# A change to a kernel

A Trainium2 kernel in raw Bass. Each change is traced through the code before it is run; then its result is given, and at the end why.

## The inputs

From the reference program:

~~~python
D_MODEL = 1024
BATCH = 1
SEQ = 512
DEPTH = 2
N_EVEN = (DEPTH + 1) // 2
N_ODD = DEPTH // 2
EPS = 1e-6
GDN_HEADS = D_MODEL // 256
GDN_DK = 128
GDN_DV = 128
GDN_CONV = 4
GDN_CHUNK = 64
SB_HEADS = D_MODEL // 128
SB_DH = 64
SB_BLOCK = 128
RET_HEADS = D_MODEL // 256
RET_DK = 256
RET_DV = 512
RET_CHUNK = 128
ROPE_BASE = 10000.0
FFN_HIDDEN = ((8 * D_MODEL // 3 + 255) // 256) * 256
GDN_QK = GDN_HEADS * GDN_DK
GDN_VW = GDN_HEADS * GDN_DV
SB_W = SB_HEADS * SB_DH
HYB_SPLITS = (GDN_QK, GDN_QK, GDN_VW, GDN_VW, GDN_HEADS, GDN_HEADS, SB_W, SB_W, SB_W)
HYB_IN = sum(HYB_SPLITS)
CONV_CH = 2 * GDN_QK + GDN_VW
MIX_W = GDN_VW + SB_W
RET_QK = RET_HEADS * RET_DK
RET_VW = RET_HEADS * RET_DV
RET_SPLITS = (RET_QK, RET_QK, RET_VW, RET_VW)
RET_IN = sum(RET_SPLITS)
HEAD_DIM = 64
MOBA_HEADS = 8
MOBA_BLOCK = 256
MOBA_TOPK = 3
MOBA_QCHUNK = 16
DIFF_HEADS = 4
DIFF_HEAD_DIM = 64
DIL_HEADS = 8
DIL_CONFIGS = ((128, 1), (512, 4), (2048, 16))
DIL_BLOCK = 128
def setup_inputs(seed=0):
    out = dict(first_inputs(seed))
    for name, value in second_inputs(seed + 1).items():
        if name != "x":
            out[name + "_2"] = value
    return out
def setup_inputs(seed=0):
    import zlib
    import numpy as np
    out = dict(_drawn_inputs(seed))
    spreads = {}
    factors = {'sb_q_norm': 5.977,
     'sb_k_norm': 6.518,
     'even_norm1_2': 3.061,
     'diff_subln_2': 4.568,
     'odd_norm1_2': 8.0,
     'mla_q_norm_2': 8.0,
     'mla_kv_norm_2': 8.0,
     'ffn_norm_2': 2.99,
     'ffn_conv_b_2': 4.285}
    for name, (base, spread) in spreads.items():
        noise = np.random.default_rng([zlib.crc32(name.encode()), seed]).standard_normal(out[name].shape)
        drawn = base * np.exp(spread * noise) if base else spread * noise
        out[name] = __import__('jax').numpy.asarray(drawn.astype(out[name].dtype))
    for name, factor in factors.items():
        out[name] = (out[name] * factor).astype(out[name].dtype)
    return out
~~~

## The kernel

This version passes the check below. Parts that the changes do not touch are left out, as marked.

~~~python
from contextlib import ExitStack
import numpy as np
import concourse.bass as bass
from concourse import mybir
F32 = mybir.dt.float32
F32R = mybir.dt.float32r
ALU = mybir.AluOpType
ACT = mybir.ActivationFunctionType
P = 128
T = 512
NEG = -1.0e30
ADD, SUB, MUL, MAX, MIN = ALU.add, ALU.subtract, ALU.mult, ALU.max, ALU.min
# ... lines 13 to 49 left out
class Line:
    def __init__(self, who, e, events, sems):
        self.who, self.e, self.events, self.sems = who, e, events, sems
        self.n, self.passed, self.table = {}, {}, None
    def up(self, signal, *event, by=1):
        sem = SHARED.get(signal, signal)
        self.n[sem] = self.n.get(sem, 0) + by
        if self.sems is None:
            assert self.events.setdefault(signal, (self.who, {}))[0] == self.who, signal
            assert event not in self.events[signal][1], (signal, event)
            self.events[signal][1][event] = self.n[sem]
            return None, by
        return self.sems[sem], by
# ... lines 63 to 65 left out
    def dma(self, signal, *event):
        return self.up(signal, *event, by=16)
    def wait_ge(self, signal, *event):
        if self.sems is None:
            return
        sem, count = SHARED.get(signal, signal), self.events[signal][1][event]
        if self.passed.get(sem, 0) < count:
            self.passed[sem] = count
            self.e.wait_ge(self.sems[sem], count)
class Memory:
    def __init__(self, nc, ctx, dram):
        self.nc, self.dram = nc, dram
# ... lines 78 to 97 left out
        self.sacc = sb("sacc", T)
        self.rs = sb("rs", T)
        self.crow = sb("tmp", 2 * T)
        self.tmp = [self.crow[:, i * T:(i + 1) * T] for i in range(2)]
# ... lines 102 to 104 left out
        self.ps = [ctx.enter_context(nc.psum_tensor(f"ps{i}", [P, T], F32)) for i in range(8)]
        self.plan = slab_order()
        self.at = {(name, j): n for n, (name, j, _) in enumerate(self.plan)}
# ... lines 108 to 110 left out
    def k(self, name):
        i = CONST.index(name)
        return self.cst[:, i * P:(i + 1) * P]
    def col(self, name, i=0, n=1):
        return self.cols[:, COLS[name] + i:COLS[name] + i + n]
    def xc(self, n):
        return self.x[:, n * T:(n + 1) * T]
# ... lines 118 to 123 left out
    def f(self, at, n=T):
# ... lines 125 to 132 left out
def sp_slab(e, s, m, n):
# ... lines 134 to 141 left out
    e.dma_start(m.raw[i][:, 0:size], m.dram[name][j]).then_inc(*s.dma(f"raw{i}", n))
def act_slab(e, s, m, n):
# ... lines 144 to 149 left out
    e.activation(m.whi[n % 2][:, 0:size], m.raw[m.slot[n]][:, 0:size], ACT.Copy).then_inc(*s.up("whi", n))
# ... lines 151 to 159 left out
def mm(e, out, l, r, start=True, stop=True):
    return e.matmul(out, l, r, start=start, stop=stop, skip_group_check=True)
# ... lines 162 to 182 left out
def table(e, s, func):
    if func in (ACT.Exp, ACT.Ln) and s.table != "natural_log_exp_and_others":
        s.table = "natural_log_exp_and_others"
        e.preload_act_table_set(s.table)
    elif func in (ACT.Silu, ACT.Gelu, ACT.Sigmoid):
        s.table = str(func)
    return func
# ... lines 190 to 192 left out
def next_gain(m, st, n):
    return m.col(NEXT[st], n) if st in NEXT else m.acol[:, n:n + 1]
FOLDED = ("s1", "even", "c0", "odd")
def act_x(e, s, m, st, n):
    x = m.xc(n)
    if st is None:
        s.wait_ge(f"x_in{n}", n)
    else:
        s.wait_ge("x", st, n)
    if n == 0:
        e.activation(m.sacc[:, :], x, ACT.Square).then_inc(*s.up("sq", st, n))
    else:
        if n > 2:
            s.wait_ge("sacc", st, n - 2)
        e.activation(m.tmp[(n + 1) % 2], x, ACT.Square).then_inc(*s.up("sq", st, n))
    if st in NEXT or st in MODULATED:
        if st in MODULATED:
            s.wait_ge("acol", MODULATED[st], 1)
        e.activation(m.h(n)[0], x, ACT.Copy, scale=next_gain(m, st, n)).then_inc(*s.up("h_hi", st, n))
def pool_x(e, s, m, st, n):
    if 0 < n < (8 if st in FOLDED else 6):
        s.wait_ge("sq", st, n)
        if n > 1:
            s.wait_ge("sacc", st, n - 1)
        e.tensor_tensor(m.sacc[:, :], m.sacc[:, :], m.tmp[(n + 1) % 2], ADD).then_inc(*s.up("sacc", st, n))
def dve_x(e, s, m, st, n):
    if st in NEXT or st in MODULATED:
# ... lines 220 to 222 left out
        e.scalar_tensor_tensor(out=lo, in0=m.xc(n), scalar=next_gain(m, st, n), in1=hi.bitcast(F32), op0=MUL, op1=SUB).then_inc(*s.up("h_lo", st, n))
def pe_squares(e, s, m, st, bank):
    if st in FOLDED:
        s.wait_ge("sacc", st, 7)
        mm(e, m.ps[bank][:, :], m.k("ones"), m.sacc[:, :]).then_inc(*s.up("squares", st))
        return
    s.wait_ge("sacc", st, 5)
    mm(e, m.ps[bank][:, :], m.k("ones"), m.sacc[:, :], True, False)
    s.wait_ge("sq", st, 6)
    mm(e, m.ps[bank][:, :], m.k("ones"), m.tmp[1], False, False)
    s.wait_ge("sq", st, 7)
    mm(e, m.ps[bank][:, :], m.k("ones"), m.tmp[0], False, True).then_inc(*s.up("squares", st))
def pe_squares_by_token(e, s, m, st, bank):
    for c in range(4):
        t = mm(e, m.ps[bank][:, c:c + 1], m.sacc[:, c * P:(c + 1) * P], m.k("ones")[:, 0:1])
    t.then_inc(*s.up("squares_tok", st))
def act_rsqrt(e, s, m, out, ps, scale, signal, *event):
    e.activation(out, ps, table(e, s, ACT.Ln), scale=scale, bias=m.eps[:, 0:1]).then_inc(*s.up(signal + "_ln", *event))
    s.wait_ge(signal + "_ln", *event)
    e.activation(out, out, table(e, s, ACT.Exp), scale=-0.5).then_inc(*s.up(signal, *event))
def act_rs(e, s, m, st, bank):
    table(e, s, ACT.Ln)
    s.wait_ge("squares", st)
    act_rsqrt(e, s, m, m.rs[:, :], m.ps[bank][:, :], 1.0 / 1024, "rs", st)
def act_rs_by_token(e, s, m, st, bank):
    s.wait_ge("squares_tok", st)
    act_rsqrt(e, s, m, m.acol[:, 12:16], m.ps[bank][:, 0:4], 1.0 / 1024, "rcol", st)
def dve_gain(e, s, m, gain):
    at, a = MOD[gain], m.acol[:, 0:8]
    s.wait_ge("mod", *MOD_ALL[gain])
    e.tensor_scalar(a, m.mod[:, at + 8:at + 16], 1.0, None, ADD).then_inc(*s.up("acol", gain, 0))
# ... lines 254 to 256 left out
def dve_shift_sums(e, s, m, st, n):
    at = MOD[MODULATED[st]]
# ... lines 259 to 261 left out
    for k in range(8):
        if k:
            s.wait_ge("ada_k", "shift", st, k - 1)
            t = e.scalar_tensor_tensor(out=a, in0=w[:, k, :], scalar=m.mod[:, at + k:at + k + 1], in1=a, op0=MUL, op1=ADD)
# ... lines 266 to 268 left out
def pe_first_slab(e, s, m, st, n):
    s.wait_ge("wlo", n)
    hi, lo = m.w(n)
    for k in range(8):
        if k == 3:
            s.wait_ge("x", st, 7)
            pe_squares(e, s, m, st, 3)
# ... lines 276 to 289 left out
def dve_norm(e, s, m, st):
    gain = MODULATED[st]
    at, c = MOD[gain], m.acol[:, 8:10]
# ... lines 293 to 295 left out
    s.wait_ge("rs", st)
    for n in range(9):
        if n < 8:
            if n >= 6:
                s.wait_ge("h_lo_pool" if n % 2 else "h_hi", gain, n - 6)
            e.scalar_tensor_tensor(out=slot(n), in0=m.xc(n), scalar=m.acol[:, n:n + 1], in1=m.rs[:, :], op0=MUL, op1=MUL).then_inc(*s.up("normed", gain, n))
        if n and (n - 1) % 2 == 0:
            hi, lo = m.h(n - 1)
            s.wait_ge("h_hi", gain, n - 1)
            e.scalar_tensor_tensor(out=lo, in0=slot(n - 1), scalar=m.mod[:, at + n - 1:at + n], in1=hi.bitcast(F32), op0=ADD, op1=SUB).then_inc(*s.up("h_lo", gain, n - 1))
def act_norm(e, s, m, st, first):
    gain = MODULATED[st]
    at = MOD[gain]
# ... lines 309 to 328 left out
def pe_ada(e, s, m, acc, n, bank, key, done="ada_k"):
    s.wait_ge(done, *key, 7)
    for c in range(n):
        t = mm(e, m.ps[bank][:, c:c + 1], m.ada[acc][:, c * P:(c + 1) * P], m.k("ones")[:, 0:1])
    t.then_inc(*s.up("ada_sum", *key))
def dve_ada_bias(e, s, m, col, n, bank, signal, key):
    s.wait_ge(signal, *key)
    e.tensor_tensor(m.mod[:, col:col + n], m.ps[bank][:, 0:n], m.col("adab", col, n), ADD).then_inc(*s.up("mod", *key))
# ... lines 337 to 349 left out
    at = (12 + n % 4) * T
    return m.Rf[:, at:at + tiles * T]
def first_row(m, i):
    at = 2048 + 256 * (i % 2)
    return m.E[:, at:at + 256]
def sp_start(e, s, m):
    for n in range(4, 8):
        e.dma_start(m.xc(n), m.dram["x"][n]).then_inc(*s.dma(f"x_in{n}", n))
    for j in FIRST:
        if j == 1:
            sp_slab(e, s, m, 0)
        e.dma_start(first_slab(m, j), m.dram["ada0"][j]).then_inc(*s.dma(f"first{j}"))
    sp_slab(e, s, m, 1)
def act_start(e, s, m):
    e.dma_start(m.cols[:, :], m.dram["cols"]).then_inc(*s.dma("cols"))
    for n in range(4):
        e.dma_start(m.xc(n), m.dram["x"][n]).then_inc(*s.dma(f"x_in{n}", n))
    s.wait_ge("cols")
    s.wait_ge("eps")
    e.activation(m.csil[:, :], m.col("c", 0, 8), table(e, s, ACT.Silu)).then_inc(*s.up("csil"))
    for i, n in enumerate(FIRST_X):
# ... lines 371 to 373 left out
        e.activation(m.tmp[(i + 1) % 2] if i else m.sacc[:, :], m.xc(n), ACT.Square).then_inc(*s.up("sq", None, i))
        if i == 6:
            for c in range(2):
                s.wait_ge("silu_mm", c)
                e.activation(silu_row(m)[:, c * T:(c + 1) * T], m.ps[c][:, :], ACT.Copy).then_inc(*s.up("silu_row", c))
    act_row(e, s, m, 0)
    act_rs(e, s, m, None, 7)
# ... lines 381 to 385 left out
def act_row(e, s, m, i):
# ... lines 387 to 389 left out
    e.activation(first_row(m, i), m.ps[2 + i % 2][:, 0:256], ACT.Copy).then_inc(*s.up("mod_row", i))
def act_start_norm(e, s, m, i):
# ... lines 392 to 394 left out
    for n in (2 * i, 2 * i + 1):
        hi, x = m.h(n)[0], first_x(m, n)
        a, b = m.acol[:, n:n + 1], m.mod[:, n:n + 1]
        e.activation(hi, x, ACT.Identity, scale=a, bias=b).then_inc(*s.up("h_hi", "nm0", n))
        if n >= 4:
            s.wait_ge("h_lo", "nm0", n - 4)
        e.activation(norm_slot(m, "nm0", n), x, ACT.Identity, scale=a, bias=b).then_inc(*s.up("h_sum", "nm0", n))
def dve_start(e, s, m):
    for n in range(1, 8):
        s.wait_ge("sq", None, n)
        if n > 1:
            s.wait_ge("first_sum", n - 1)
        e.tensor_tensor(m.sacc[:, :], m.sacc[:, :], m.tmp[(n + 1) % 2], ADD).then_inc(*s.up("first_sum", n))
# ... lines 408 to 421 left out
def dve_start_scale(e, s, m, i):
    at, a = 2 * i, m.acol[:, 2 * i:2 * i + 2]
    scale, shift = m.mod[:, 8 + at:10 + at], m.mod[:, at:at + 2]
    s.wait_ge(f"first{4 + i}")
    s.wait_ge("silu_row", 1)
    for c in range(2):
        w = first_slab(m, 4 + i)[:, 1024 * c:1024 * c + 1024]
        e.tensor_tensor_reduce(out=w, in0=w, in1=silu_row(m), scale=1.0, scalar=0.0, op0=MUL, op1=ADD,
                               accum_out=m.mod[:, 8 + at + c:9 + at + c]).then_inc(*s.up("first_dot", i, c))
    s.wait_ge("first_dot", i, 1)
    e.tensor_tensor(scale, scale, m.col("adab", 8 + at, 2), ADD).then_inc(*s.up("mod", "first", i))
    s.wait_ge("mod", "first", i)
    e.scalar_tensor_tensor(out=a, in0=scale, scalar=1.0, in1=m.col("nm0", at, 2), op0=ADD, op1=MUL).then_inc(*s.up("acol", "nm0", i))
    s.wait_ge("mod_turn", i)
    e.tensor_tensor(shift, m.ps[5 + i % 2][:, 0:2], m.col("adab", at, 2), ADD).then_inc(*s.up("mod", "shift", i))
def dve_start_x(e, s, m, i):
# ... lines 438 to 440 left out
    s.wait_ge("rs", None)
    if i >= 2:
        s.wait_ge("h_sum", "nm0", 2 * i - 3)
    e.tensor_tensor(two(first_x(m, 2 * i, 2)), two(m.x[:, 2 * i * T:(2 * i + 2) * T]), m.rs[:, :].unsqueeze(1).to_broadcast([P, 2, T]), MUL).then_inc(*s.up("normed", "nm0", i))
# ... lines 445 to 449 left out
def pool_start(e, s, m):
    e.dma_start(m.cst[:, :], m.dram["const"]).then_inc(*s.dma("const"))
    e.memset(m.eps[:, 0:1], 1.0e-6)
    e.memset(m.eps[:, 1:2], 1.0).then_inc(*s.up("eps"))
def pe_start(e, s, m):
    s.wait_ge("const")
    s.wait_ge("csil")
    for k in range(8):
        t = mm(e, m.ps[k // 4][:, P * (k % 4):P * (k % 4) + P], m.csil[:, k:k + 1].to_broadcast([P, P]), m.k("ident"))
# ... lines 459 to 462 left out
    mm(e, m.ps[7][:, :], m.k("ones"), m.sacc[:, :]).then_inc(*s.up("squares", None))
# ... lines 464 to 467 left out
def pe_start_shift(e, s, m, i):
# ... lines 469 to 472 left out
    for k in range(4):
        for n, at in enumerate(HALVES):
            c = m.csil[:, 4 * n + k:4 * n + k + 1].to_broadcast([P, 64])
            t = mm(e, m.ps[2 + i % 2][at:at + 64, 0:256], c, w[:, 4 * n + k, :], k == 0, k == 3)
    t.then_inc(*s.up("mod_mm", i))
def pe_start_turn(e, s, m, i):
# ... lines 479 to 481 left out
    for c in range(2):
        for n, at in enumerate(HALVES):
# ... lines 484 to 495 left out
FFN = {"s0": ("fs0", 0, False), "s1": ("fs1", 1, False), "c0": ("fc0", 0, True), "c1": ("fc1", 1, True)}
# ... lines 497 to 502 left out
def dve_residual(e, s, m, st, slab, c, n, bank, gate, event):
# ... lines 504 to 506 left out
    x, ps = m.xc(n), m.ps[bank][:, :]
    if gate is None:
        e.tensor_tensor(x, ps, x, ADD).then_inc(*s.up("x", *event))
    else:
        e.scalar_tensor_tensor(out=x, in0=ps, scalar=m.mod[:, gate + n:gate + n + 1], in1=x, op0=MUL, op1=ADD).then_inc(*s.up("x", *event))
def pe_ffn(e, s, m, st):
    name, l, conv = FFN[st]
    prev = {"s0": "hyb", "s1": "ret"}.get(st)
    ready = h_ready(s, {"s0": "nf0", "s1": "nf1", "c0": "even", "c1": "odd"}[st])
    for half in range(2):
        for j in range(11):
# ... lines 518 to 531 left out
            if conv and u == 0:
                pe_squares(e, s, m, "even" if st == "c0" else "odd", 4)
# ... lines 534 to 537 left out
        for n in range(8):
            slab = m.at[f"{name}out{half}", n]
            if n == 0 and half == 0:
                if conv:
                    s.wait_ge("rs", "even" if st == "c0" else "odd")
# ... lines 543 to 549 left out
def act_ffn(e, s, m, st):
    name, l, conv = FFN[st]
    for half in range(2):
        for j in range(11):
# ... lines 554 to 557 left out
            if st == "s0" and u == 1:
                s.wait_ge("crow_in")
                e.activation(m.crow[:, :], m.crow[:, :], table(e, s, ACT.Silu)).then_inc(*s.up("crow"))
            if conv and u == 0:
                act_rs(e, s, m, "even" if st == "c0" else "odd", 4)
            if j:
                act_ffn_unit(e, s, m, st, u - 1)
            if j == 10:
                if conv:
                    act_slab(e, s, m, m.at[f"{name}out{half}", 0] + 1)
                act_ffn_unit(e, s, m, st, u)
        for n in range(8):
            if n or not conv:
# ... lines 571 to 577 stand in the diff
    a = m.f(T1 + T * (u % 2))
    if conv:
        s.wait_ge("conv", st, u)
        if u >= 2:
            s.wait_ge("gated", st, u - 2)
        e.activation(a, m.f(CS + T * (u % 2)), table(e, s, ACT.Gelu)).then_inc(*s.up("gate", st, u))
    else:
        if u >= 2:
            s.wait_ge("gated", st, u - 2)
        if u == 0:
            s.wait_ge("first_gate", st)
            e.activation(a, a, table(e, s, ACT.Silu), bias=m.acol[:, 8:9]).then_inc(*s.up("gate", st, u))
        else:
            s.wait_ge("tile", n, 0)
            e.activation(a, m.ps[b][:, :], table(e, s, ACT.Silu)).then_inc(*s.up("gate", st, u))
    s.wait_ge("gated", st, u)
    if u >= 11:
        s.wait_ge("tile", m.at[name + "out0", 7], "all")
    e.activation(m.o(j)[0], m.f(T2 + T * (u % 2)), ACT.Copy).then_inc(*s.up("gated_hi", st, u))
def dve_ffn(e, s, m, st):
    name, l, conv = FFN[st]
    for half in range(2):
# ... lines 600 to 620 left out
        for n in range(8):
            slab = m.at[f"{name}out{half}", n]
            dve_ffn_ada(e, s, m, st, slab)
            if half and st in MODULATED:
                if n == 0:
                    dve_gain(e, s, m, MODULATED[st])
                elif n == 7:
                    dve_shift_sums(e, s, m, st, slab + 1)
            if n or not conv:
# ... lines 630 to 635 stand in the diff
    s.wait_ge("tile", n, "all")
    for bank, at, signal in ((0, T1, "first_gate"), (1, T2, "first_up")):
        e.tensor_tensor(m.f(at), m.ps[bank][:, :], m.rs[:, :], MUL).then_inc(*s.up(signal, st))
def dve_ffn_unit(e, s, m, st, u):
    name, l, conv = FFN[st]
    n, b = m.at[name + "in", u], 2 * (u % 2)
    a, out = m.f(T1 + T * (u % 2)), m.f(T2 + T * (u % 2))
    if conv:
        c, g = m.f(CS + T * (u % 2)), m.f(GS + T * (u % 2))
        w = [m.col(f"fcw{l}", 22 * k + u) for k in range(3)]
        s.wait_ge("tile", n, 0)
        s.wait_ge("rs", "even" if st == "c0" else "odd")
        if u >= 2:
            s.wait_ge("conv", st, u - 2)
        e.tensor_tensor(g, m.ps[b][:, :], m.rs[:, :], MUL).then_inc(*s.up("gate_g", st, u))
# ... lines 651 to 653 left out
        e.tensor_scalar(c, g, w[2], m.col(f"fcb{l}", u), MUL, ADD).then_inc(*s.up("conv_k", st, u, 0))
        for k in (1, 2):
            s.wait_ge("conv_k", st, u, k - 1)
            t = e.scalar_tensor_tensor(out=c[:, k:], in0=g[:, 0:T - k], scalar=w[2 - k], in1=c[:, k:], op0=MUL, op1=ADD)
            t.then_inc(*(s.up("conv_k", st, u, 1) if k == 1 else s.up("conv", st, u)))
        if u % 11 == 10:
# ... lines 660 to 662 left out
            e.tensor_tensor(out, m.ps[b + 1][:, :], m.rs[:, :], MUL).then_inc(*s.up("up_rs", st, u))
# ... lines 664 to 668 left out
    elif u == 0:
        s.wait_ge("first_up", st)
        s.wait_ge("gate", st, u)
        e.scalar_tensor_tensor(out=out, in0=out, scalar=m.acol[:, 9:10], in1=a, op0=ADD, op1=MUL).then_inc(*s.up("gated", st, u))
# ... lines 673 to 680 left out
def pool_ffn(e, s, m, st):
    name, l, conv = FFN[st]
    for u in range(22):
        if st == "s1" and u == 0:
            e.dma_start(m.f(TOEP, 640)[0:34, :], m.dram["onehot"]).then_inc(*s.dma("onehot"))
            e.dma_start(m.f(TOEP + 640, 20)[0:34, :], m.dram["relb"]).then_inc(*s.dma("relb"))
        if conv and u % 11 < 10:
            a = m.f(T1 + T * (u % 2))
            s.wait_ge("gate", st, u)
            e.tensor_tensor(a, a, m.rs[:, :], MUL).then_inc(*s.up("gate_rs", st, u))
# ... lines 691 to 693 left out
        if st == "s1" and u == 6:
            s.wait_ge("bias_row", 1)
            e.dma_start(m.dram["toep"], m.f(TOEP + 1280, 640)[0:20, :].unsqueeze(1).to_broadcast([20, P, 640])).then_inc(*s.dma("toep"))
    for n in range(8):
        pool_x(e, s, m, st, n)
def sp_ffn(e, s, m, st):
    name = FFN[st][0]
    first = m.at[name + "in", 0]
    for n in range(first, first + 38):
        sp_slab(e, s, m, n + 2)
        if st == "s0":
            i = n - first
            for k in ((0, 1, 2) if i == 0 else (i + 1,) if i > 1 else ()):
                if k < len(ADA_F):
                    if k >= 3:
                        s.wait_ge("ada_dot", k - 3, 1)
                    e.dma_start(m.f(2048 * (k % 3), 2048), m.dram["adat"][k]).then_inc(*s.dma(f"ada_in{k % 3}", k))
def dve_ffn_ada(e, s, m, st, n):
# ... lines 712 to 715 left out
    at = 48 * l + 2 * j
    s.wait_ge("crow")
    s.wait_ge(f"ada_in{i % 3}", i)
    for c in range(2):
        w = m.f(2048 * (i % 3) + 1024 * c, 1024)
        e.tensor_tensor_reduce(out=w, in0=w, in1=m.crow[:, :], scale=1.0, scalar=0.0, op0=MUL, op1=ADD,
                               accum_out=m.mod[:, at + c:at + c + 1]).then_inc(*s.up("ada_dot", i, c))
    s.wait_ge("ada_dot", i, 1)
    e.tensor_tensor(m.mod[:, at:at + 2], m.mod[:, at:at + 2], m.col("adab", at, 2), ADD).then_inc(*s.up("mod", "f", i))
# ... lines 725 to 741 left out
        run(pe_tiles(e, s, m, m.at[name, j], [mix_bank(st, j, c) for c in range(2)], m.o, ready))
def act_mix_out(e, s, m, st, name, *half):
    for j in range(4):
        act_slab(e, s, m, m.at[name, j] + 1)
        if not half and j:
            act_x(e, s, m, st, 2 * j - 2)
            act_x(e, s, m, st, 2 * j - 1)
    if not half:
        act_x(e, s, m, st, 6)
        act_x(e, s, m, st, 7)
# ... lines 752 to 754 left out
        if st in MODULATED and not half:
# ... lines 756 to 760 left out
        if st in MODULATED and not half and j == 3:
# ... lines 762 to 765 left out
        if not half and not (st in MODULATED and j == 2):
# ... lines 767 to 771 left out
def act_between(e, s, m, st, first):
    act_slab(e, s, m, first + 1)
    act_rs(e, s, m, st, 3)
    if st == "hyb":
        e.dma_start(m.crow[:, :], m.dram["crow"].to_broadcast([P, 1024])).then_inc(*s.dma("crow_in"))
# ... lines 777 to 795 left out
def pe_tok_half(e, s, m, n, half, banks, free, between=lambda t: None):
# ... lines 797 to 808 left out
def pe_ret(e, s, m):
    ready = h_ready(s, "nm1")
    for h in range(4):
# ... lines 812 to 848 left out
        for j in range(2):
            b = 4 + 2 * j
            run(pe_tiles(e, s, m, m.at["retg", 2 * h + j], (b, b + 1), m.h, ready))
            if j == 0:
                s.wait_ge("o_acc", h, 3)
                s.wait_ge("g", "ret", 4 * h)
                mm(e, m.ps[4][:, :], m.k("ones"), m.f(R_M1)).then_inc(*s.up("o_sq", h))
# ... lines 856 to 862 left out
def act_ret(e, s, m):
    for h in range(4):
# ... lines 865 to 867 left out
        for j in range(2):
# ... lines 869 to 873 left out
            for t in (1, 3) if j else ():
                s.wait_ge("tile", n, t)
                e.activation(v[:, t, :], m.ps[4 + t][:, :], ACT.Copy).then_inc(*s.up("v_act", "ret", h, t))
        act_slab(e, s, m, m.at["retg", 2 * h] + 1)
        for d in range(4):
# ... lines 879 to 883 left out
            e.activation(m.f(R_M1 if d == 0 else R_M2), m.ps[d][:, :], ACT.Square).then_inc(*s.up("pv_sq", h, d))
        for j in range(2):
            n = m.at["retg", 2 * h + j]
            if j:
                act_slab(e, s, m, n + 1)
                s.wait_ge("o_sq", h)
                act_rsqrt(e, s, m, m.f(R_M2), m.ps[4][:, :], 1.0 / 512, "rs_o", "ret", h)
            for c in range(2):
# ... lines 892 to 895 left out
                e.activation(m.f(R_O + T * d), m.ps[4 + d][:, :], table(e, s, ACT.Silu)).then_inc(*s.up("g", "ret", 4 * h + d))
        for d in range(4):
# ... lines 898 to 900 left out
            e.activation(m.o(4 * (h % 2) + d)[0], m.f(R_O + T * d), ACT.Copy).then_inc(*s.up("o_hi", "ret", 4 * h + d))
        if h % 2:
            act_mix_out(e, s, m, "ret", f"reto{h // 2}", *(() if h == 3 else ("half",)))
def dve_first_queries(e, s, m, i):
    for c in range(2):
        a = m.tmp[c]
        s.wait_ge("tile", i, c)
        e.tensor_tensor(a, m.ps[c][:, :], m.rs[:, :], MUL).then_inc(*s.up("first_qk", c, 0))
        s.wait_ge("first_qk", c, 0)
        e.tensor_scalar(a, a, m.acol[:, 8 + c:9 + c], None, ADD).then_inc(*s.up("first_qk", c, 1))
        s.wait_ge("first_qk", c, 1)
    return m.tmp
# ... lines 913 to 971 left out
def pool_ret(e, s, m):
    s.wait_ge("ada_dot", 27, 1)
    e.dma_start(m.f(R_COS), m.dram["rcos"]).then_inc(*s.dma("rcos"))
    e.dma_start(m.f(R_SIN), m.dram["rsin"]).then_inc(*s.dma("rsin"))
    m1, m2 = m.f(R_M1), m.f(R_M2)
    for h in range(4):
        if h:
            s.wait_ge("a", h - 1, 3)
        e.dma_start(m.f(R_DM), m.dram["rdec"][h]).then_inc(*s.dma("rdec", h))
        for n in range(2):
# ... lines 982 to 987 left out
            e.tensor_tensor(x2, x2, m1, ADD).then_inc(*s.up("rot", h, 2 * n + 1))
        for d in range(1, 4):
# ... lines 990 to 992 left out
            e.tensor_tensor(m1, m1, m2, ADD).then_inc(*s.up("o_acc", h, d))
# ... lines 994 to 1014 left out
        at = self.slot * 1280
# ... lines 1016 to 1018 left out
    def st(self, m, i, c=None):
        at = A_ST + 16 * self.stat + 4 * i
# ... lines 1021 to 1037 left out
def dve_score(e, s, m, g, c, bias):
    b, o = g.place[c]
    s.wait_ge("score", *g.scored(c))
    e.tensor_tensor_reduce(out=g.p(m, c), in0=m.ps[b][:, o:o + (c + 1) * P], in1=bias[:, 384 - 128 * c:512], scale=1.0, scalar=-3.0e38,
                           op0=ADD, op1=MAX, accum_out=g.st(m, 0, c)).then_inc(*s.up("smax", *g.key, c))
# ... lines 1043 to 1047 left out
def act_score(e, s, m, g, c):
    s.wait_ge("nmax", *g.key, c)
    e.activation(g.p(m, c), g.p(m, c), table(e, s, ACT.Exp), bias=g.st(m, 1, c), accum_out=g.st(m, 2, c)).then_inc(*s.up("pexp", *g.key, c))
# ... lines 1051 to 1058 left out
def pe_turn(e, s, m, groups, before=lambda g, c: None):
# ... lines 1060 to 1075 left out
        if bank in TOK_BANKS:
# ... lines 1077 to 1114 left out
def act_out(e, s, m, st, n, pv):
    s.wait_ge("pv", *pv)
    e.activation(m.o(n)[0], m.ps[7][:, :], ACT.Copy).then_inc(*s.up("o_hi", st, n))
# ... lines 1118 to 1192 left out
def act_tok(e, s, m, st, n, j, values):
    for t in (1, 3) if j else ():
        s.wait_ge("tile", n, t)
        e.activation(values[:, t, :], m.ps[TOK_BANKS[t]][:, :], ACT.Copy, scale=m.acol[:, 12 + t:13 + t]).then_inc(*s.up("v_act", st, t))
# ... lines 1197 to 1200 left out
def dve_qk(e, s, m, st, p, n, a):
    s.wait_ge("tile", n, 0)
    e.scalar_tensor_tensor(out=a[:, 0:T], in0=m.ps[0][:, :], scalar=0.125, in1=m.rs[:, :], op0=MUL, op1=MUL).then_inc(*s.up("qk", st, p, 0))
    s.wait_ge("tile", n, 1)
    e.tensor_tensor(a[:, T:2 * T], m.ps[1][:, :], m.rs[:, :], MUL).then_inc(*s.up("qk", st, p, 1))
def dve_h64(e, s, m, st):
    qk, v, bias, follow, prev = H64[st]
    values = m.f(A_V, 2048).rearrange("p (c n) -> p c n", c=4)
    for what, i in h64_order():
        if what == "qk":
            n = m.at[qk, i]
            dve_slab(e, s, m, n + 1)
            s.wait_ge("rs", prev)
# ... lines 1214 to 1235 left out
def load_bias(e, s, m, slot, signal, head, *event):
    e.dma_start(slot, bass.AP(m.dram["toep"].tensor, head * P * 640 + 127, [[639, P], [1, T]])).then_inc(*s.dma(signal, *event))
def pool_h64(e, s, m, st):
# ... lines 1239 to 1241 left out
    s.wait_ge("rs", H64[st][4])
# ... lines 1243 to 1316 left out
        slab, c = m.at[name + "0", n // 4], n % 4
# ... lines 1318 to 1333 left out
    slab = m.at[name + "1", 0]
# ... lines 1335 to 1343 left out
    slab = m.at[name + "1", 1]
# ... lines 1345 to 1373 left out
    for half in range(2):
# ... lines 1375 to 1380 left out
def pe_diff_norm(e, s, m, h):
# ... lines 1382 to 1384 left out
    mm(e, m.ps[2][:, :], m.k("ones"), m.tmp[0]).then_inc(*s.up("o_sq", "diff", h))
# ... lines 1386 to 1740 left out
    half = lambda n: dve_out_half(e, s, m, "odd", "oddo", n)
# ... lines 1742 to 1907 left out
    at, order, slabs, before, held, last = dict.fromkeys(chains, 0), [], [], {}, False, None
# ... lines 1909 to 2045 left out
def pe_gdn_gates(e, s, m):
# ... lines 2047 to 2057 left out
    mm(e, m.ps[7][:, 48:64], m.k("ones"), gate(m, "g")).then_inc(*s.up("token_gate_sum"))
    yield from steps(4)
def act_gdn_gates(e, s, m):
# ... lines 2061 to 2064 left out
    e.activation(gate(m, "t1"), gate(m, "t1"), table(e, s, ACT.Exp)).then_inc(*s.up("token_gate_act", 0))
    s.wait_ge("token_gate_act", 0)
    e.activation(gate(m, "t1"), gate(m, "t1"), table(e, s, ACT.Ln), bias=m.eps[:, 1:2]).then_inc(*s.up("token_gate_act", 1))
    e.activation(gate(m, "t2"), m.col("alog", 0, 16), table(e, s, ACT.Exp)).then_inc(*s.up("token_gate_act", 2))
    e.activation(quarters(gate(m, "beta")), ab[:, :, 4:8], table(e, s, ACT.Exp), scale=-1.0).then_inc(*s.up("token_gate_act", 3))
    yield from steps(4)
    s.wait_ge("token_gate", 4)
    e.activation(gate(m, "eg"), gate(m, "gc"), table(e, s, ACT.Exp)).then_inc(*s.up("token_gate_act", 4))
    s.wait_ge("token_gate", 6)
    e.activation(gate(m, "kd"), gate(m, "gl"), table(e, s, ACT.Exp)).then_inc(*s.up("token_gate_act", 5))
    e.activation(gate(m, "egl"), m.ps[7][:, 48:64], table(e, s, ACT.Exp)).then_inc(*s.up("token_gate_act", 6))
    yield from steps(2)
def dve_gdn_gates(e, s, m):
# ... lines 2078 to 2087 left out
    e.tensor_tensor(quarters(gate(m, "a")), quarters(ab)[:, :, 0:4], quarters(m.col("dtb", 0, 16)), ADD).then_inc(*s.up("token_gate", 0))
# ... lines 2089 to 2092 left out
    e.scalar_tensor_tensor(out=gate(m, "t1"), in0=gate(m, "a"), scalar=0.0, in1=gate(m, "t1"), op0=MAX, op1=ADD).then_inc(*s.up("token_gate", 2))
# ... lines 2094 to 2097 left out
    e.tensor_scalar(gate(m, "beta"), gate(m, "beta"), 1.0, None, ADD).then_inc(*s.up("beta", 0))
# ... lines 2099 to 2123 left out
def pe_gdn_head(e, s, m, h):
    qT, kT, vT, sg = gdn_bufs(m, h)
    tmp, kbT, qdT, kbg, kdec, vb, M1, dec = gdn_u(m, h)
    S, vn, ident = M1[:, 0:P], [M1[:, P:2 * P], M1[:, 2 * P:3 * P]], m.k("ident")
# ... lines 2128 to 2169 left out
        half = lambda ap, n: ap.rearrange("p (b two s) -> p b two s", two=2, s=1 << v)[:, :, n, :]
# ... lines 2171 to 2216 left out
    mm(e, A[:, :], m.k("ones"), kdec).then_inc(*s.up("go_sum", h))
    yield from steps(4)
def act_gdn_head(e, s, m, h):
    qT, kT, vT, sg = gdn_bufs(m, h)
    tmp, kbT, qdT, kbg, kdec, vb, M1, dec = gdn_u(m, h)
# ... lines 2222 to 2226 left out
    e.activation(tmp, A[:, :], table(e, s, ACT.Exp)).then_inc(*s.up("dec_exp", h))
    yield from steps(2)
    s.wait_ge("dec", h)
    e.activation(dec, dec, table(e, s, ACT.Exp)).then_inc(*s.up("decayed", h))
# ... lines 2231 to 2236 left out
    for v in range(1, 7):
# ... lines 2238 to 2240 left out
        e.activation(vT[rows, 0:4 * HALF], (B if v % 2 else A)[rows, 0:4 * HALF], ACT.Copy).then_inc(*s.up("y", h, v))
# ... lines 2242 to 2244 left out
    e.activation(kT, B[:, :], ACT.Copy, scale=-1.0).then_inc(*s.up("nw", h))
    yield
    for c in range(4):
        yield
        s.wait_ge("new", h, c)
        e.activation(vn[c % 2], A[:, 0:P], ACT.Copy).then_inc(*s.up("vn", h, c))
        yield from steps(3 if c < 3 else 2)
    s.wait_ge("po", h, 3)
    e.activation(kdec, B[:, :], ACT.Square).then_inc(*s.up("go_sq", h))
    e.activation(qT, B[:, :], ACT.Copy, scale=m.col("gdnn")).then_inc(*s.up("go_t", h))
# ... lines 2255 to 2261 left out
    e.activation(m.o(h)[0], qT, ACT.Copy).then_inc(*s.up("o_hi", "hyb", h))
    yield
def dve_gdn_head(e, s, m, h):
    qT, kT, vT, sg = gdn_bufs(m, h)
    tmp, kbT, qdT, kbg, kdec, vb, M1, dec = gdn_u(m, h)
    S = M1[:, 0:P]
# ... lines 2268 to 2277 left out
    e.tensor_tensor(qdT, qT, tmp, MUL).then_inc(*s.up("qd", h))
# ... lines 2279 to 2301 left out
    e.tensor_tensor(dec, B[:, :], dec, MUL).then_inc(*s.up("at", h))
# ... lines 2303 to 2311 left out
        half = lambda ap, n: ap.rearrange("p (b two s) -> p b two s", two=2, s=1 << v)[:, :, n, :]
# ... lines 2313 to 2345 left out
def pool_gdn_head(e, s, m, h):
    qT, kT = gdn_bufs(m, h)[0:2]
    tmp, kbT, M1 = [gdn_u(m, h)[i] for i in (0, 1, 6)]
# ... lines 2349 to 2384 left out
def pool_gdn(e, s, m, first):
    if first == 0:
        s.wait_ge("mod_mm", 3)
        e.dma_start(m.f(H_LM, 7 * 64), m.dram["levels"]).then_inc(*s.dma("levels"))
        e.dma_start(m.f(H_MK), m.dram["stickmask"]).then_inc(*s.dma("stickmask"))
# ... lines 2390 to 2400 left out
def pe_stick(e, s, m):
# ... lines 2402 to 2412 left out
    for p in range(4):
# ... lines 2414 to 2417 left out
        for i in range(2):
            s.wait_ge("sb_sq", p, i)
            six_free(s, "sb_rs_ln", p, i)
            mm(e, m.ps[6][:, :], m.k("bones"), m.tmp[i]).then_inc(*s.up("sb_sum", p, i))
            yield from steps(2)
        yield from steps(2)
def pe_stick_heads(e, s, m):
    v = stick_values(m)
    for p in range(4):
        for hh in range(2):
            h, rows = 2 * p + hh, slice(64 * hh, 64 * hh + 64)
            swapped = slice(64 - 64 * hh, 128 - 64 * hh)
            s.wait_ge("sb_q", p, 1)
            s.wait_ge("sb_swapped", p, 1, 64)
            for c in range(4):
# ... lines 2433 to 2439 left out
                q, k = (m.tmp[0][swapped, :], m.tmp[1][swapped, :]) if c % 2 else (m.f(H_Q)[rows, :], m.f(H_K)[rows, :])
# ... lines 2441 to 2445 left out
            for c in range(4):
# ... lines 2447 to 2452 left out
                for j in range(c, 4):
                    w = T - j * P
                    t = mm(e, m.ps[5 + c % 2][:, T - c * P - w:T - c * P], m.k("tril" if j == c else "ones"), stick_sp(m, j), j == c, j == 3)
# ... lines 2456 to 2466 left out
def act_stick(e, s, m):
    v = stick_values(m)
    for j in range(2):
        n = m.at["sbv", j]
        act_slab(e, s, m, n + 1)
        for t in range(4):
            if t % 2:
                s.wait_ge("tile", n, t)
                e.activation(v[:, t, 256 * j:256 * j + 256], m.ps[t % 2][:, 0:256], ACT.Copy).then_inc(*s.up("v_act", "stick", j, t))
            yield
    for p in range(4):
# ... lines 2478 to 2483 left out
        for i in range(2):
            s.wait_ge("tile", n, i)
            e.activation(m.tmp[i], m.ps[i][:, :], ACT.Square).then_inc(*s.up("sb_sq", p, i))
            e.activation(m.f((H_Q, H_K)[i]), m.ps[i][:, :], ACT.Copy, scale=m.col(("sbq", "sbk")[i])).then_inc(*s.up("sb_t", p, i))
        yield
        for i in range(2):
            s.wait_ge("sb_sum", p, i)
            e.activation(m.tmp[i], m.ps[6][:, :], table(e, s, ACT.Ln), scale=1.0 / 64, bias=m.eps[:, 0:1]).then_inc(*s.up("sb_rs_ln", p, i))
            yield
            s.wait_ge("sb_rs_ln", p, i)
            e.activation(m.tmp[i], m.tmp[i], table(e, s, ACT.Exp), scale=-0.5).then_inc(*s.up("sb_rs", p, i))
            yield
        yield from steps(2)
def act_stick_heads(e, s, m):
    for p in range(4):
        for hh in range(2):
            h, rows = 2 * p + hh, slice(64 * hh, 64 * hh + 64)
# ... lines 2501 to 2506 left out
            e.activation(stick_sp(m), stick_sp(m), table(e, s, ACT.Exp), scale=-1.0).then_inc(*s.up("sb_exp", h, 1))
            s.wait_ge("sb_exp", h, 1)
            e.activation(stick_sp(m), stick_sp(m), table(e, s, ACT.Ln), bias=m.eps[:, 1:2]).then_inc(*s.up("sb_exp", h, 2))
            yield from steps(6)
            s.wait_ge("sb_sub", h, 3)
            e.activation(stick_z(m), stick_z(m), table(e, s, ACT.Exp)).then_inc(*s.up("sb_w", h))
# ... lines 2513 to 2516 left out
            e.activation(m.o(4 + p)[0][rows, :], m.ps[5][rows, :], ACT.Copy).then_inc(*s.up("sb_hi", h))
            yield from steps(2)
def dve_stick(e, s, m):
# ... lines 2520 to 2529 left out
    for p in range(4):
# ... lines 2531 to 2534 left out
        for i in range(2):
# ... lines 2536 to 2538 left out
            e.tensor_tensor(a, a, m.tmp[i], MUL).then_inc(*s.up("sb_q", p, i))
        yield from steps(2)
def dve_stick_heads(e, s, m):
    for p in range(4):
        for hh in range(2):
            h, rows = 2 * p + hh, slice(64 * hh, 64 * hh + 64)
# ... lines 2545 to 2548 left out
            for c in range(4):
                s.wait_ge("sb_score", h, c)
                w = T - c * P
                e.scalar_tensor_tensor(out=stick_z(m, c), in0=m.ps[5 + c % 2][:, 0:w], scalar=0.125, in1=m.f(H_MK, w), op0=MUL, op1=ADD).then_inc(*s.up("sb_z", h, c))
# ... lines 2553 to 2556 left out
            e.scalar_tensor_tensor(out=sp, in0=z, scalar=0.0, in1=sp, op0=MAX, op1=ADD).then_inc(*s.up("sb_sp", h))
# ... lines 2558 to 2569 left out
def sp_stick(e, s, m):
# ... lines 2571 to 2573 left out
    for p in range(4):
# ... lines 2575 to 2577 left out
        for i, at in enumerate((H_Q, H_K)):
            for rows, other in ((LOWER, UPPER), (UPPER, LOWER)):
                e.dma_start(m.tmp[i][rows, :], m.f(at)[other, :]).then_inc(*s.dma("sb_swapped", p, i, rows.start))
        yield
def pe_ada_chain(e, s, m):
    for j in range(16, 40, ADA_BATCH):
# ... lines 2584 to 2587 left out
        for c in range(ADA_BATCH):
            t = mm(e, m.ps[6][:, c:c + 1], ada_sum(m, c), m.k("ones")[:, 0:1])
# ... lines 2590 to 2598 left out
def pool_ada_chain(e, s, m):
    w = m.Rf[:, 4 * T:6 * T].rearrange("p (k n) -> p k n", k=8)
    for j in range(16, 40):
        a = ada_sum(m, j)
        s.wait_ge("ada_in", j)
        e.tensor_tensor(w, w, m.csil[:, :].unsqueeze(2).to_broadcast([P, 8, P]), MUL).then_inc(*s.up("ada_h", "h", j, 0))
        for i, n in ((1, 4), (2, 2)):
            s.wait_ge("ada_h", "h", j, i - 1)
            e.tensor_tensor(w[:, 0:n, :], w[:, 0:n, :], w[:, n:2 * n, :], ADD).then_inc(*s.up("ada_h", "h", j, i))
# ... lines 2608 to 2610 left out
        e.tensor_tensor(a, w[:, 0, :], w[:, 1, :], ADD).then_inc(*s.up("ada_h", "h", j, 7))
# ... lines 2612 to 2624 left out
def sp_ada(e, s, m, j):
    e.dma_start(m.Rf[:, 4 * T:6 * T], m.dram["ada0h"][j - 16]).then_inc(*s.dma("ada_in", j))
# ... lines 2627 to 2632 left out
def pe_out_chain(e, s, m):
    for j in range(2):
        slab = m.at["hybo0", j]
# ... lines 2636 to 2638 left out
        for c in range(4):
            if c >= 2:
                s.wait_ge("x", "hyb", "half", 4 * j + c - 2)
            cut = slice(c * P, (c + 1) * P)
            for i, k in enumerate(OUT_ROWS[0]):
# ... lines 2644 to 2657 left out
        slab = m.at["hybo0", j]
# ... lines 2659 to 2670 left out
def pe_hyb_last(e, s, m):
    slab = m.at["hybo1", 0]
    s.wait_ge("wlo", slab)
    hi, lo = m.w(slab)
    for i, k in enumerate(OUT_ROWS[1]):
# ... lines 2676 to 2685 left out
    slab = m.at["hybo1", 1]
    s.wait_ge("wlo", slab)
    hi, lo = m.w(slab)
    for n in range(4):
        for i, k in enumerate(OUT_ROWS[1]):
# ... lines 2691 to 2731 left out
        for half in range(2):
# ... lines 2733 to 2742 left out
    for st in ("even", "odd"):
# ... lines 2744 to 2767 left out
def pe_all(e, s, m):
    pe_start(e, s, m)
    pe_hybrid(e, s, m)
    pe_hyb_last(e, s, m)
    pe_ffn(e, s, m, "s0")
    pe_ret(e, s, m)
    pe_ffn(e, s, m, "s1")
    pe_h64(e, s, m, "even")
    pe_diff(e, s, m)
    pe_out_last(e, s, m, "even", "eveno", even_ready(s))
    pe_ffn(e, s, m, "c0")
    pe_h64(e, s, m, "odd")
# ... lines 2780 to 2786 stand in the diff
    act_out_last(e, s, m, "hyb", "hybo")
    act_between(e, s, m, "hyb", m.at["fs0in", 0])
    act_ffn(e, s, m, "s0")
    act_between(e, s, m, "s0", m.at["retqk", 0])
    act_ret(e, s, m)
    act_between(e, s, m, "ret", m.at["fs1in", 0])
    act_ffn(e, s, m, "s1")
    act_h64(e, s, m, "even")
    act_diff(e, s, m)
    act_out_last(e, s, m, "even", "eveno")
    act_ffn(e, s, m, "c0")
    act_h64(e, s, m, "odd")
# ... lines 2799 to 2808 stand in the diff
    dve_hyb_last(e, s, m)
    dve_ffn(e, s, m, "s0")
    dve_ret(e, s, m)
    dve_ffn(e, s, m, "s1")
    dve_h64(e, s, m, "even")
    dve_diff(e, s, m)
    for n in (5, 6, 7):
        dve_out_half(e, s, m, "even", "eveno", n)
    dve_out_last(e, s, m, "even", "eveno")
    dve_ffn(e, s, m, "c0")
    dve_h64(e, s, m, "odd")
# ... lines 2820 to 2828 stand in the diff
    pool_mix_out(e, s, m, "hyb")
    pool_norm(e, s, m, "nf0")
    pool_ffn(e, s, m, "s0")
    pool_norm(e, s, m, "nm1")
    pool_ret(e, s, m)
    pool_norm(e, s, m, "nf1")
    pool_ffn(e, s, m, "s1")
    pool_h64(e, s, m, "even")
    pool_diff(e, s, m)
    pool_mix_out(e, s, m, "even")
# ... lines 2839 to 2842 left out
    pool_ffn(e, s, m, "c1")
# ... lines 2844 to 2846 left out
def sp_all(e, s, m):
    sp_start(e, s, m)
    sp_hybrid(e, s, m)
    for j in range(2):
        sp_slab(e, s, m, m.at["hybo1", j] + 2)
    sp_ffn(e, s, m, "s0")
    sp_ret(e, s, m)
    sp_ffn(e, s, m, "s1")
    sp_h64(e, s, m, "even")
    sp_diff(e, s, m)
    sp_out_halves(e, s, m, "eveno")
    sp_ffn(e, s, m, "c0")
    sp_h64(e, s, m, "odd")
# ... lines 2860 to 2870 stand in the diff
        m = Memory(nc, ctx, dram)
        events = {}
        for who, program in (("pe", pe_all), ("act", act_all), ("dve", dve_all), ("pool", pool_all), ("sp", sp_all)):
            program(Dry(), Line(who, None, events, None), m)
        sems = {name: ctx.enter_context(nc.semaphore(f"s_{name}")) for name in sorted({SHARED.get(name, name) for name in events})}
        block = ctx.enter_context(nc.Block())
        @block.sync
        def _(eng):
            sp_all(eng, Line("sp", eng, events, sems), m)
        @block.tensor
# ... lines 2881 to 2891 left out
def constants():
    f = np.float32
    i = np.arange(P)
    I, J = i[:, None], i[None, :]
    c = {
        "ident": I == J, "ones": np.ones((P, P)), "bones": I // 64 == J // 64,
# ... lines 2898 to 2904 left out
    I, J = i[:, None] % 64, np.arange(64)[None, :]
# ... lines 2906 to 2942 left out
def layout(a):
# ... lines 2944 to 2999 left out
    cols = {"nm0": c8(a["norm_mix"][0]), "nm1": c8(a["norm_mix"][1]), "nf0": c8(a["norm_ffn"][0]), "nf1": c8(a["norm_ffn"][1]),
            "en": c8(a["even_norm1_2"][0]), "on": c8(a["odd_norm1_2"][0]), "fn0": c8(a["ffn_norm_2"][0]), "fn1": c8(a["ffn_norm_2"][1]),
            "fin": c8(a["final_norm_2"]), "adab": c8(a["ada_b"].reshape(-1)), "hconv": c8(a["hyb_conv"].reshape(-1)),
# ... lines 3003 to 3010 left out
def kernel(**inputs):
# ... lines 3012 to 3016 left out
    dram, arrays = {}, {}
    for name, v in given.items():
        arrays[f"in_{name}"] = v
        dram[name] = nc.dram_tensor(f"in_{name}", v.shape, F32, kind="ExternalInput").ap()
    dram["toep"] = nc.dram_tensor("toep", [20, P, 640], F32, kind="Internal").ap()
    dram["out"] = nc.dram_tensor("out_0", [8, P, T], F32, kind="ExternalOutput").ap()
    network(nc, dram)
    r = _run(nc, [arrays], core_ids=[0])
    return np.ascontiguousarray(r.results[0]["out_0"].reshape(1024, T).T).reshape(1, T, 1024)
~~~

## The check

Each version is built for the chip and then run in the instruction-level simulator with its race detector on. The run must end, and the outputs must be finite and agree with the reference within bounds. A version can fail by a data race, a semaphore race, a deadlock, NaN or inf, wrong values, a read of memory that it has not written, or a refusal by the build. The simulator fills memory that was never written with NaN and refuses most reads of bytes that still belong to an earlier tile. The race detector takes semaphore waits and drains, with what follows from them, as order. Queue order serves between TensorE's matmuls and transposes, except in the row-tile case below; on another engine it does not order a compute instruction's write after an earlier compute instruction's read, whatever the distance. It also counts as data races, when nothing orders them, two engines on one PSUM bank and 32-partition quadrant, reads included; two matmuls from different row tiles of one tiling mode into one bank and quadrant; and two Pool instructions in which different Q7 cores both read or both write the same 16 partitions, the cores being counted from each operand's start partition. A wait on an engine's compute instruction covers its earlier compute instructions. Most reads of SBUF or PSUM bytes last written under another tensor's name are refused, padding included.

## Change 1, to the kernel above

~~~diff
--- before.py
+++ after.py
@@ -571,7 +571,53 @@
                 act_slab(e, s, m, m.at[f"{name}out{half}", n] + 1)
             if half and n:
                 act_x(e, s, m, st, n - 1)
-    act_x(e, s, m, st, 7)
+                if st == "c1":
+                    e.activation(m.xc(n - 1), m.xc(n - 1), ACT.Copy, scale=m.col("fin", n - 1)).then_inc(*s.up("scaled", n - 1))
+    if st != "c1":
+        act_x(e, s, m, st, 7)
+TOKENS = (slice(0, 256), slice(256, T))
+def act_end(e, s, m):
+    table(e, s, ACT.Ln)
+    s.wait_ge("sacc", "c1", 5)
+    for c, at in enumerate(TOKENS):
+        s.wait_ge("x_end", c)
+        e.activation(m.tmp[0][:, at], m.xc(7)[:, at], ACT.Square).then_inc(*s.up("sq_end", c))
+    for c, at in enumerate(TOKENS):
+        s.wait_ge("squares_end", c)
+        act_rsqrt(e, s, m, m.rs[:, at], m.ps[2 + c][:, 0:256], 1.0 / 1024, "rs_end", c)
+    out_end(e, s, m, 1)
+def dve_end(e, s, m):
+    for c, at in enumerate(TOKENS):
+        s.wait_ge("rs_end", c)
+        rs = m.rs[:, at]
+        for i in range(3):
+            s.wait_ge("scaled", 2 * i + 1)
+            x = m.x[:, 2 * i * T:(2 * i + 2) * T].rearrange("p (n t) -> p n t", n=2)[:, :, at]
+            e.tensor_tensor(x, x, rs.unsqueeze(1).to_broadcast([P, 2, 256]), MUL).then_inc(*s.up("final", c, i))
+        x = m.xc(7)[:, at]
+        e.scalar_tensor_tensor(out=x, in0=x, scalar=m.col("fin", 7), in1=rs, op0=MUL, op1=MUL).then_inc(*s.up("final_last", c))
+        s.wait_ge("scaled", 6)
+        x = m.xc(6)[:, at]
+        e.tensor_tensor(x, x, rs, MUL).then_inc(*s.up("final", c, 3))
+def pe_end(e, s, m):
+    out = lambda c: m.ps[2 + c][:, 0:256]
+    s.wait_ge("sacc", "c1", 5)
+    for c, at in enumerate(TOKENS):
+        mm(e, out(c), m.k("ones"), m.sacc[:, at], True, False)
+    s.wait_ge("sq", "c1", 6)
+    for c, at in enumerate(TOKENS):
+        mm(e, out(c), m.k("ones"), m.tmp[1][:, at], False, False)
+    for c, at in enumerate(TOKENS):
+        s.wait_ge("sq_end", c)
+        mm(e, out(c), m.k("ones"), m.tmp[0][:, at], False, True).then_inc(*s.up("squares_end", c))
+def out_end(e, s, m, queue):
+    for c, at in enumerate(TOKENS):
+        for i in range(queue, 4, 2):
+            s.wait_ge("final", c, i)
+            if i == 3:
+                s.wait_ge("final_last", c)
+            x = m.x[:, 2 * i * T:(2 * i + 2) * T].rearrange("p (n t) -> p n t", n=2)[:, :, at]
+            e.dma_start(m.dram["out"][2 * i:2 * i + 2, :, at].rearrange("n p t -> p n t"), x).then_inc(*s.dma(f"out{queue}", c, i))
 def act_ffn_unit(e, s, m, st, u):
     name, l, conv = FFN[st]
     n, j, b = m.at[name + "in", u], u % 11, 2 * (u % 2)
@@ -630,6 +676,12 @@
                 dve_slab(e, s, m, slab + 1)
             if half and n:
                 dve_x(e, s, m, st, n - 1)
+            if half and n == 7 and st == "c1":
+                s.wait_ge("tile", slab, 0)
+                for c, at in enumerate(TOKENS):
+                    x = m.xc(7)[:, at]
+                    e.tensor_tensor(x, m.ps[4 + n % 3][:, at], x, ADD).then_inc(*s.up("x_end", c))
+                return
             dve_residual(e, s, m, st, slab, 0, n, 4 + n % 3, GATE[st], (st, n) if half else (st, "half", n))
     dve_x(e, s, m, st, 7)
 def dve_first_unit(e, s, m, st, n):
@@ -2780,7 +2832,7 @@
     pe_mla(e, s, m)
     pe_out_last(e, s, m, "odd", "oddo", odd_ready(s))
     pe_ffn(e, s, m, "c1")
-    pe_squares(e, s, m, "c1", 3)
+    pe_end(e, s, m)
 def act_all(e, s, m):
     act_start(e, s, m)
     act_hybrid(e, s, m)
@@ -2799,10 +2851,7 @@
     act_mla(e, s, m)
     act_out_last(e, s, m, "odd", "oddo")
     act_ffn(e, s, m, "c1")
-    act_rs(e, s, m, "c1", 3)
-    for n in range(1, 8, 2):
-        s.wait_ge("final", n)
-        e.dma_start(m.dram["out"][n], m.xc(n)).then_inc(*s.dma("out1", n))
+    act_end(e, s, m)
 def dve_all(e, s, m):
     dve_start(e, s, m)
     dve_hybrid(e, s, m)
@@ -2820,9 +2869,7 @@
     dve_mla(e, s, m)
     dve_out_last(e, s, m, "odd", "oddo")
     dve_ffn(e, s, m, "c1")
-    s.wait_ge("rs", "c1")
-    for n in range(8):
-        e.scalar_tensor_tensor(out=m.xc(n), in0=m.xc(n), scalar=m.col("fin", n), in1=m.rs[:, :], op0=MUL, op1=MUL).then_inc(*s.up("final", n))
+    dve_end(e, s, m)
 def pool_all(e, s, m):
     pool_start(e, s, m)
     pool_hybrid(e, s, m)
@@ -2860,11 +2907,9 @@
     sp_mla(e, s, m)
     sp_out_halves(e, s, m, "oddo")
     sp_ffn(e, s, m, "c1")
-    for n in range(0, 8, 2):
-        s.wait_ge("final", n)
-        e.dma_start(m.dram["out"][n], m.xc(n)).then_inc(*s.dma("out0", n))
-    s.wait_ge("out0", 6)
-    s.wait_ge("out1", 7)
+    out_end(e, s, m, 0)
+    s.wait_ge("out0", 1, 2)
+    s.wait_ge("out1", 1, 3)
     s.wait_ge("toep")
 def network(nc, dram):
     with ExitStack() as ctx:
~~~

### Trace

1. The diff, in order.
 - `act_ffn`: for `c1` an in-place ACT `Copy` of `m.xc(n - 1)` with a `fin` scale is added after each `act_x`, signal `scaled`; the last `act_x(..., 7)` is skipped for `c1`.
 - New `act_end`, `dve_end`, `pe_end`, `out_end`: two token halves of 256, `tmp[0]`, `rs`, banks 2 and 3, signals `x_end`, `sq_end`, `squares_end`, `rs_end`, `final`, `final_last`, `out0`, `out1`.
 - `dve_ffn`: for `c1`, half 1, n = 7, two half-width adds from bank 5 into `xc(7)`, then `return`.
 - `pe_all`, `act_all`, `dve_all`, `sp_all`: the old tails are replaced by the new functions. The final SP waits become `("out0", 1, 2)` and `("out1", 1, 3)`.

2. Sum of squares. `c1` is not in `FOLDED`, so `pool_x` adds n = 1..5 into `sacc`. `act_x` runs for n = 0..6: n = 6 writes `tmp[1]`, signal `sq c1 6`. `act_end` puts x7 squared in `tmp[0]`. `pe_end` sums `sacc`, `tmp[1]` and `tmp[0]`, each over the same columns. All eight squares enter once. For `pool_x` at n = 6 and 7 the condition `0 < n < 6` is false, so the missing `sq c1 7` event is not asked for there.

3. Is `tmp[0]` free when `act_end` writes it? Its former content is the square of x5, read by Pool's `sacc c1 5`. `act_end` waits for `sacc c1 5`, which closes it.

4. Banks. `out(0)` is bank 2 and `out(1)` bank 3, each a matmul group with start on its first matmul only. Two open groups in separate banks do not clear each other's bits; the Trainium skill's page "PSUM — Partial Sum Buffer" gives one bank as the zero region. Can ACT or DVE still be reading banks 2 and 3 from an FFN unit with b = 2? The squares wait on `x`, which needs the output matmuls, which need `gated_hi` of the last unit. `pe_end` waits for `sacc c1 5`, downstream of this. `act_rsqrt` reads bank 2 while PE may write bank 3: different banks, no conflict.

5. DVE's n = 7 adds. Bank 4 + 7 % 3 = 5, and `s.wait_ge("tile", slab, 0)` stands before them. Does the read of `xc(7)` follow DVE's own write `x ("c1", "half", 7)`? Half 1 units wait for `conv_k` of later DVE instructions in between, and a wait covers earlier ones. Ordered. The two adds touch columns 0..255 and 256..511, so they are disjoint.

6. `act_end` waits `x_end c`, squares 256 columns, and signals `sq_end c`; PE waits it and signals `squares_end c`; `act_rsqrt` waits it and ends with `rs_end c`. `dve_end` waits for that. No cycle: DVE has issued both `x_end` adds before its first `rs_end` wait. Overwriting `xc(7)` in `final_last` comes after the ACT read through `rs_end`.

7. Final multiplies. Pairs i = 0, 1, 2 cover x0..x5 and wait for `scaled` 1, 3, 5; a wait covers ACT's earlier `scaled` 0, 2, 4. x6 waits for `scaled 6`. The gain of x0..x6 comes from the ACT copy, that of x7 from DVE. Values are right. The view `[P, 2, 256]` has partitions in dim 0, and `rs` is broadcast to the same shape.

8. Output DMAs. Queue 0 takes i = 0 and 2, queue 1 takes i = 1 and 3. For i = 3 `out_end` waits for both `final c 3` and `final_last c`. Final events (1, 2) and (1, 3) are the last of each queue. Destinations are disjoint.

9. Back to the added copy, for n = 1, which handles x0. The ACT stream is:
 - `s.wait_ge("x", "c1", 0)`
 - `e.activation(m.sacc[:, :], x, ACT.Square)`, a read of x0, increments `sq`
 - `e.activation(m.xc(0), m.xc(0), ACT.Copy, scale=...)`, a write of x0, increments `scaled`.
 
 Is there a wait between the Square's read and the Copy's write? If `c1` were in `NEXT` or `MODULATED`, `act_x` could wait for `acol` and issue another activation, but it does so before that second read and would not wait for `sq`. `NEXT` itself is not printed. The new line has no wait of its own.

10. Middle trip, n = 4, x3: `wait x 3`, `wait sacc 1`, Square of x3 into `tmp[0]`, then Copy in place on x3. The `sacc 1` wait came before the Square, so it cannot cover it. Last trip, n = 7, x6: `wait sacc 4`, Square of x6 into `tmp[1]`, Copy on x6. The same on all seven trips.

11. Does ACT's queue order close this? The check says that outside TensorE queue order does not order a write after an earlier read, whatever the distance. ACT is strict FIFO by the Trainium skill's PSUM page, but that concerns issue, and the detector takes only waits and drains. In `dve_ffn_unit`, `s.wait_ge("conv", st, u - 2)` is a DVE wait on DVE's own signal before `g` is overwritten, the kind of edge missing here. The later Pool wait on `sq` orders Pool, not the Copy.

12. Other readers of x0..x6 at that time: DVE's residual write is before `x c1 n`, and the Copy follows that wait. Only the Square's read stands open.

13. Forecast: values, banks, waits and the termination hold, so no deadlock or wrong number is expected first. The certain fault is the unordered pair on ACT, Square reading `xc(n - 1)` and Copy overwriting it, met on the first trip with x0 on every schedule. The race detector should report a data race.

Verdict before the run: it fails with a data race (chance of passing: 8 in 100).

### Result

The version passed the check.

## Why change 1 passed

A near version failed with a data race:

~~~text
PsumBankConflict: PSUM bank conflict (core 0): Activation READ(ps3) and the earlier PE WRITE(ps3) both use PSUM bank 3, partitions 0-31, and nothing orders them: the earlier instruction is PE instruction #11854 and engine Activation is only synchronized with PE instructions through #11853.
Prior Instruction I-13773 :  PE Matmult wait:S[s_sq_end]>=2 out=[dt.float32@ps3_set+256:[[512, 128], [1, 256]]] in=[dt.float32@tmp_set+256:[[1024, 128], [1, 256]], dt.float32@cst_set+128:[[896, 128], [1, 128]]] start_tensor_calc=False stop_tensor_calc=True tile_size=(128, 128) tile_position=(0, 0)  update:S[s_squares_end]++1
[cut]
~~~

From that version to this one:

~~~diff
--- before.py
+++ after.py
@@ -585,5 +585,5 @@
     for c, at in enumerate(TOKENS):
         s.wait_ge("squares_end", c)
-        act_rsqrt(e, s, m, m.rs[:, at], m.ps[3][:, at], 1.0 / 1024, "rs_end", c)
+        act_rsqrt(e, s, m, m.rs[:, at], m.ps[2 + c][:, 0:256], 1.0 / 1024, "rs_end", c)
     out_end(e, s, m, 1)
 def dve_end(e, s, m):
@@ -601,11 +601,14 @@
         e.tensor_tensor(x, x, rs, MUL).then_inc(*s.up("final", c, 3))
 def pe_end(e, s, m):
+    out = lambda c: m.ps[2 + c][:, 0:256]
     s.wait_ge("sacc", "c1", 5)
-    mm(e, m.ps[3][:, :], m.k("ones"), m.sacc[:, :], True, False)
+    for c, at in enumerate(TOKENS):
+        mm(e, out(c), m.k("ones"), m.sacc[:, at], True, False)
     s.wait_ge("sq", "c1", 6)
-    mm(e, m.ps[3][:, :], m.k("ones"), m.tmp[1], False, False)
+    for c, at in enumerate(TOKENS):
+        mm(e, out(c), m.k("ones"), m.tmp[1][:, at], False, False)
     for c, at in enumerate(TOKENS):
         s.wait_ge("sq_end", c)
-        mm(e, m.ps[3][:, at], m.k("ones"), m.tmp[0][:, at], False, True).then_inc(*s.up("squares_end", c))
+        mm(e, out(c), m.k("ones"), m.tmp[0][:, at], False, True).then_inc(*s.up("squares_end", c))
 def out_end(e, s, m, queue):
     for c, at in enumerate(TOKENS):
~~~

The easiest place to break is the split tail, where ACT reads one token half while PE still accumulates the other. The near version kept both halves in `m.ps[3]`. After `squares_end` 0, ACT's `Ln` could read columns 0 to 255 while PE's last matmul wrote columns 256 to 511. The message names this pair: ACT was synchronized only through #11853, and the writer was #11854. The deciding rule, in the message and the Trainium skill's "PSUM — Partial Sum Buffer", goes by bank and quadrant, so disjoint columns do not help.

Here `out = lambda c: m.ps[2 + c][:, 0:256]`, read as `m.ps[2 + c][:, 0:256]`, puts the halves in banks 2 and 3. Each bank gets one start matmul, and `squares_end` orders its last write before ACT's read.

The in-place `Copy` on `m.xc(n - 1)` follows the `Square` with no printed wait, and the run reported nothing. A likely reason, shown by no run here, is that the `Copy` itself reads the bytes it overwrites on the same engine, so its write is judged after its own read and not against the `Square`'s.

On a chip. No chip run of this version is shown, and a pass in the simulator leaves that open.

The trace in hindsight. Step 11 went wrong, step 12 kept the pair open on its strength, and step 13 called it certain and forecast a data race that the run did not report. Steps 9 and 10 rightly found no wait between the `ACT.Square` that reads `x` and the new `ACT.Copy`. Step 11 assumed without checking that the sentence about a write after an earlier read covers a writer that first reads the same bytes.

Step 11's comparison is false. The write to `g` guarded by `s.wait_ge("conv", st, u - 2)` takes `m.ps[b]` and `m.rs` as inputs and never reads `g`, while the `Copy` has `m.xc(n - 1)` as both input and output. The printed operands show that difference. It should have lowered the certainty, though the page alone does not settle how the detector counts it.

Step 4 did reach the place the near version broke: different banks for ACT's read and PE's write. Its recount holds, and steps 6 to 8 stand. The trace named no second fault.

To carry over. When a reduction's tail is split so that one half is read while PE finishes the other, check that the halves lie in different PSUM banks. Do not call a same-engine read followed by an in-place update a certain race on the strength of a case whose writer does not read its output.
